# A change to a kernel

A Trainium2 kernel in raw Bass. Each change is traced through the code before it is run; then its result is given, and at the end why.

## The inputs

From the reference program:

~~~python
D_MODEL = 1024
BATCH = 1
SEQ = 256
DEPTH = 2
N_A_LAYERS = DEPTH // 2
N_B_LAYERS = DEPTH - N_A_LAYERS
D_FF = 2816
EPS = 1e-6
NEG = -1e30
M_HEADS = 8
M_DV = D_MODEL // M_HEADS
M_DQK = M_DV // 2
M_CHUNK = 64
N_QH = 16
N_KVH = 4
HEAD_DIM = 64
CMP_BLOCK = 32
CMP_STRIDE = 16
CMP_HIDDEN = 256
SEL_BLOCK = 64
SEL_TOPK = 16
WINDOW = 512
Q_BLOCK = 64
FORCE_SCORE = 1e4
N_MIXERS = 4
BLOCK_Q = 128
LN_EPS = 1e-5
RMS_EPS = 1e-6
DN_ALPHA = (2 * DEPTH) ** 0.25
DN_BETA = (8 * DEPTH) ** -0.25
ROPE_THETA = 500000.0
ROPE_FRACTION = 4
FOX_HEADS = 8
FOX_HEAD_DIM = D_MODEL // FOX_HEADS
DSA_HEADS = 8
DSA_HEAD_DIM = D_MODEL // DSA_HEADS
DSA_ROPE_DIM = DSA_HEAD_DIM // ROPE_FRACTION
DSA_NOPE_DIM = DSA_HEAD_DIM - DSA_ROPE_DIM
DSA_KV_RANK = 128
IDX_HEADS = 8
IDX_DIM = 64
IDX_ROPE_DIM = IDX_DIM // ROPE_FRACTION
TOPK_MAX = 256
RWKV_HEAD_DIM = 64
RWKV_HEADS = D_MODEL // RWKV_HEAD_DIM
RWKV_DECAY_LORA = 64
RWKV_AAA_LORA = 64
RWKV_GN_EPS = 64e-5
RET_HEADS = 4
def setup_inputs(seed=0):
    out = dict(first_inputs(seed))
    for name, value in second_inputs(seed + 1).items():
        if name != "x":
            out[name + "_2"] = value
    return out
def setup_inputs(seed=0):
    import zlib
    import numpy as np
    out = dict(_drawn_inputs(seed))
    spreads = {}
    factors = {'ffn_norm': 2.954,
     'a_g_head': 5.048,
     'kv_norm': 8.0,
     'cmp_pe': 8.0,
     'k_norm': 8.0,
     'b_q_norm': 8.0,
     'dsa_kv_norm_g_2': 8.0}
    for name, (base, spread) in spreads.items():
        noise = np.random.default_rng([zlib.crc32(name.encode()), seed]).standard_normal(out[name].shape)
        drawn = base * np.exp(spread * noise) if base else spread * noise
        out[name] = jnp.asarray(drawn.astype(out[name].dtype))
    for name, factor in factors.items():
        out[name] = (out[name] * factor).astype(out[name].dtype)
    return out
~~~

## The kernel

This version passes the check below. Parts that the changes do not touch are left out, as marked.

~~~python
from contextlib import ExitStack
import numpy as np
import concourse.bass as bass
from concourse import mybir
F32 = mybir.dt.float32
F32R = mybir.dt.float32r
U32 = mybir.dt.uint32
I32 = mybir.dt.int32
ALU = mybir.AluOpType
ACT = mybir.ActivationFunctionType
AX = mybir.AxisListType.X
P = 128
D = 1024
T = 256
KT = D // P
# ... lines 16 to 18 left out
NI = FF // FC
# ... lines 20 to 22 left out
BIG = 1e30
# ... lines 24 to 26 left out
HEADS = 8
QH, KVH, HD = 16, 4, 64
NCMP = 15
C_ID = 0
# ... lines 31 to 71 left out
def program(nc, a, out):
    A_CHUNK, B_CHUNK = "A", "B"
    stages = {
        "mlstm": (a["a_w_in"][0], [(A_CHUNK, 2048, 16), (A_CHUNK, 2064, 512), (A_CHUNK, 2576, 512),
# ... lines 76 to 84 stand in the diff
    order = ["ffn0", "mlstm", "mlstm_out", "ffn1", "kv", "ffn2", "nsa", "nsa_out", "ffn3",
             "fox", "fox_out", "dsa", "dsa_out"]
    outs = {"mlstm_out": a["a_w_out"][0], "nsa_out": a["b_w_out"][0], "fox_out": a["fox_w_out_2"],
            "dsa_out": a["dsa_w_out_2"]}
    first_piece, first_chunk, pieces = {}, {}, []
    n_chunks = 0
    for name in order:
        first_piece[name] = len(pieces)
        first_chunk[name] = n_chunks
        if name.startswith("ffn"):
            pieces += [None] * (3 * NI + (4 if name == "ffn2" else 0))
        elif name in outs:
# ... lines 97 to 103 left out
    with ExitStack() as ctx:
# ... lines 105 to 108 left out
        PS = ctx.enter_context(nc.psum_tensor("PS", [P, 8, 512], F32))
# ... lines 110 to 114 left out
        XH = sb("XH", [P, KT, T], F32R)
        XL = sb("XL", [P, KT, T], F32R)
# ... lines 117 to 138 left out
        nmin = sb("nmin", [P, 96])
        zsum = sb("zsum", [P, 96])
        rz = sb("rz", [P, 96])
# ... lines 142 to 144 left out
        arena = sb("arena", [P, AW])
# ... lines 146 to 149 left out
        ident = con[:, C_ID:C_ID + P]
# ... lines 151 to 154 left out
        def carve(start, *sizes):
            views, at = [], start
# ... lines 157 to 189 left out
        MIX = AW - 4096
        t_S, t_PT = carve(MIX, 2048, 2048)
# ... lines 192 to 201 left out
        t_S = t_S.rearrange("p (b j s) -> p b j s", b=2, j=4)
        t_PT = t_PT.rearrange("p (b s j t) -> p b s j t", b=2, s=2, j=4)
# ... lines 204 to 208 left out
        f_qT, f_kT, f_v, f_gate, d_sel = carve(0, 2048, 2048, 2048, 2048, 384)
        f_qT = f_qT.rearrange("p (k t) -> p k t", k=KT)
        f_kT = f_kT.rearrange("p (k t) -> p k t", k=KT)
        f_v = f_v.rearrange("p (s d) -> p s d", s=NT)
        f_gate = f_gate.rearrange("p (k t) -> p k t", k=KT)
        f_cm = xs[:, :, :].rearrange("p t d -> p (t d)").rearrange("p (h s) -> p h s", h=HEADS)
        z_mix = scr[:, :].rearrange("p (k t) -> p k t", k=KT)
# ... lines 216 to 235 left out
        lo_done = sem("lo_done")
        used = sem("used")
# ... lines 238 to 248 left out
        x_ready = sem("x_ready")
# ... lines 250 to 256 left out
        acc_done = sem("acc_done")
        h_part = sem("h_part")
        chunk_ps = sem("chunk_ps")
        chunk_act = sem("chunk_act")
        chunk_dve = sem("chunk_dve")
# ... lines 262 to 273 left out
        s_ready = sem("s_ready")
        masked = sem("masked")
        expd = sem("expd")
        scaled = sem("scaled")
        pt_ps = sem("pt_ps")
        pt_act = sem("pt_act")
        pt_dve = sem("pt_dve")
        pv_done = sem("pv_done")
        z_raw = sem("z_raw")
        z_hi = sem("z_hi")
        z_ready = sem("z_ready")
# ... lines 285 to 311 left out
        def x_at(name, t, k):
            if name in whole_banks:
                return x_base[name] + 2 * t + k // 4 + 1
            return x_base[name] + 8 * t + k + 1
# ... lines 316 to 333 left out
        unit0 = {"nsa": 0, "fox": 16, "dsa": 20}
# ... lines 335 to 338 left out
        zstage = {"nsa": 0, "fox": 1, "dsa": 2}
# ... lines 340 to 348 left out
        def piece_end(stage):
            later = [p for p in first_piece.values() if p > first_piece[stage]]
            return min(later) if later else NP
# ... lines 352 to 356 left out
        def cmp_piece(kv):
            return first_piece["ffn2"] + in_piece(2, cmp_after[kv]) + 2
        def out_of(f, i):
            return 3 * i + 4 + inserted(f, i + 2) if i < NI - 1 else 3 * i + 2 + inserted(f, NI)
        def turn_bank(name, t, w):
            if name == "mlstm_out":
                return 4 + 2 * t + w
# ... lines 364 to 371 stand in the diff
        def second_tiles(u):
            return sum(unit_t[:u + 1])
        O_ps = PS[:, 6:8, :].rearrange("p b (k t) -> p (b k) t", t=P)
        acc_ps = PS[:, 0:4, :].rearrange("p (t w) n -> p t w n", t=NT)
        block = ctx.enter_context(nc.Block())
        @block.sync
        def _(sp):
            sp.dma_start(h[:, 1, :], a["x"][0, P:T, :]).then_inc(x_in[1], 16)
            def free_slot(p):
                if p >= SLOTS:
                    sp.wait_ge(used, p - SLOTS + 1)
            for name in order:
                p0 = first_piece[name]
# ... lines 385 to 471 left out
        def _(pe):
            mm, tr = nc.tensor.matmul, nc.tensor.transpose
# ... lines 474 to 477 left out
            def product(o, terms, start, stop):
                for i, (xh, xl, wh, wl) in enumerate(terms):
                    mm(o, xl, wh, start=start and i == 0, stop=False, skip_group_check=True)
                    mm(o, xh, wl, start=False, stop=False, skip_group_check=True)
                for i, (xh, _, wh, _) in enumerate(reversed(terms)):
                    last = mm(o, xh, wh, start=False, stop=stop and i == len(terms) - 1, skip_group_check=True)
                return last
            def parts(p, k):
                return (whi[:, p % SLOTS, :].rearrange("p (k n) -> p k n", k=k),
                        wlo[:, p % SLOTS, :].rearrange("p (k n) -> p k n", k=k))
# ... lines 488 to 520 left out
            def out_piece(p, k0, XHs, XLs, first, last_piece, then=None, between=None):
                wh, wl = parts(p, 2)
# ... lines 523 to 536 left out
            def ffn(f, during=None):
                name = f"ffn{f}"
                p0, n0 = first_piece[name], f * NI
                def first_half(t):
                    banks = []
                    for half in range(2):
                        wh, wl = parts(p0 + half, 4)
# ... lines 544 to 558 left out
                def in_products(i, t):
# ... lines 560 to 564 left out
                    for half in range(2):
                        if t == 0:
                            pe.wait_ge(lo_done, p + half + 1)
                        wh, wl = parts(p + half, 4)
# ... lines 569 to 581 left out
                def out_step(i, between=None):
                    p = p0 + out_of(f, i)
                    pe.wait_ge(gl_done, n0 + i + 1)
                    pe.wait_ge(lo_done, p + 1)
# ... lines 586 to 589 left out
                if f == 0:
                    pe.wait_ge(params_in, 16 * 9)
                    tr(PS[:, 7, 0:R_ALL], rowsb[0:R_ALL, :], con[0:R_ALL, 0:R_ALL]).then_inc(par_ps, 1)
# ... lines 593 to 602 left out
                in_half(NI - 1, 0)
                in_half(NI - 1, 1)
                out_step(NI - 2, lambda: turn_g(NI - 1))
                out_step(NI - 1)
# ... lines 607 to 615 stand in the diff
                whole = n * KT <= PIECE
                ps = [(end - 1, 8)] if whole else [(end - 2, 4), (end - 1, 4)]
                pe.wait_ge(lo_done, end)
                if c == 0:
                    banks = []
                    for w in range(2):
                        wh, wl = parts_n(end - 1, 8, n) if whole else parts_n(end - 2 + w, 4, n)
                        k0 = 4 * w if whole else 0
                        banks.append((w, [(4 * w + k, wh[:, k0 + k, :], wl[:, k0 + k, :]) for k in range(4)]))
                    for t in range(NT):
                        o = PS[:, b0 + t, 0:n]
# ... lines 627 to 630 left out
                        for w, ks in banks:
# ... lines 632 to 634 left out
                            if t == 1 and (w == 1 or not whole):
                                last.then_inc(used, 1)
                    return
                tiles = range(NT) if kind == A_CHUNK else range(n // P)
                for m in tiles:
                    for i, (p, kn) in enumerate(ps):
                        wh, wl = parts_n(p, kn, n)
# ... lines 642 to 645 left out
                        else:
                            o = PS[:, b0 + m // 2, (m % 2) * T:(m % 2) * T + T]
                            cols = slice(m * P, m * P + P)
                            terms = [(wh[:, k, cols], wl[:, k, cols], XH[:, kn * i + k, :], XL[:, kn * i + k, :])
                                     for k in range(kn)]
                        last = product(o, terms, start=i == 0, stop=i == len(ps) - 1)
                        if m == tiles[-1]:
                            last.then_inc(used, 1)
                        if m == tiles[len(tiles) // 2 - 1] and i == len(ps) - 1:
                            last.then_inc(chunk_ps, 1)
                    if m == 0 and then:
                        for w in range(2):
                            turn_h(then, 0, w)
# ... lines 659 to 684 stand in the diff
                            for w in range(2):
                                turn_h(then_turns[name], 0, w)
            def side(name):
                k = side_no[name]
# ... lines 689 to 694 left out
            def attend(stage, scores, values, finish=None):
                todo, u0 = units[stage], unit0[stage]
                def score(i):
                    t, g, b = todo[i]
                    u, w = u0 + i, P * (todo[i][0] + 1)
                    if i >= 2:
                        pe.wait_ge(masked, 4 * (u - 1))
                    bank = PS[:, 2 * (u % 2):2 * (u % 2) + 2, :].rearrange("p b n -> p (b n)")
                    for j in range(4):
                        last = scores(bank[:, place(j, w):place(j, w) + w], t, g, b, j, w)
                    last.then_inc(s_ready, 1)
                def turn_p(i):
                    u, t = u0 + i, todo[i][0]
                    pe.wait_ge(scaled, 4 * (u + 1))
                    if u:
                        pe.wait_ge(pt_act, u)
                    if second_tiles(u - 1) and u:
                        pe.wait_ge(pt_dve, second_tiles(u - 1))
                    for s in range(t + 1):
                        for j in range(4):
                            last = tr(PS[:, 4 + s, j * P:j * P + P], t_S[:, u % 2, j, s * P:s * P + P], ident)
                    last.then_inc(pt_ps, 1)
                def value(i):
                    u, (t, g, b) = u0 + i, todo[i]
                    pe.wait_ge(pt_act, u + 1)
                    if t:
                        pe.wait_ge(pt_dve, second_tiles(u))
                    if i and todo[i - 1][0] != t:
                        if finish:
                            finish(0)
                        pe.wait_ge(z_ready, 2 * zstage[stage] + 1)
                    values(t, g, b, t_PT[:, u % 2, :, :, :]).then_inc(pv_done, 1)
                score(0)
                for i in range(len(todo)):
                    if i + 1 < len(todo):
                        score(i + 1)
                    if i:
# ... lines 732 to 737 stand in the diff
                        for s in range(t + 1):
                            last = mm(O_ps[:, 4 * g + j, :], V(s, 4 * g + j), PT[:, s, j, :],
                                      start=s == 0, stop=s == t, skip_group_check=True)
                    return last
                return values
            pe.wait_ge(id_in, 16)
            pe.wait_ge(par_in, 16)
            tr(PS[:, 5, 0:32], rowsb[0:32, :], con[0:32, 0:32]).then_inc(par_ps, 1)
# ... lines 746 to 753 left out
            pe.wait_ge(chunk_act, first_chunk["mlstm"] + 1)
            pe.wait_ge(chunk_dve, first_chunk["mlstm"] + 1)
# ... lines 756 to 827 left out
            def blocks(kv):
                o = side(f"c{kv}")
                pe.wait_ge(side_src, src_no[f"c{kv}"])
                for i in range(2):
                    p = cmp_piece(kv) + i
                    pe.wait_ge(lo_done, p + 1)
                    wh, wl = parts(p, 8)
# ... lines 835 to 905 left out
            def n_values(t, g, b, PT):
                if b == 0:
                    for jj in range(2):
                        mm(O_ps[:, 2 * g + jj, :], VB[:, g, jj, :], n_cpT[:, t, g, :], start=jj == 0, stop=False,
                           skip_group_check=True)
                for s in range(t + 1):
                    for par_ in range(2):
                        last = mm(O_ps[64 * par_:64 * par_ + 64, 2 * g:2 * g + 2, :],
                                  VTS[:, b, s, HD * g:HD * g + HD], PT[:, s, par_:4:2, :], start=False,
                                  stop=b == 1 and s == t, skip_group_check=True)
                return last
# ... lines 917 to 951 stand in the diff
                if t == 1:
                    for w in range(2):
                        turn_h("dsa", 1, w)
                for c in range(3):
                    n, end = stages["dsa"][1][c][2], chunk_end("dsa", c)
                    whole = n * KT <= PIECE
                    if t == 0:
                        pe.wait_ge(lo_done, end)
                    for i, (p, kn) in enumerate([(end - 1, 8)] if whole else [(end - 2, 4), (end - 1, 4)]):
                        wh, wl = parts_n(p, kn, n)
                        pe.wait_ge(x_ready, x_at("dsa", t, kn * i + kn - 1))
# ... lines 963 to 965 left out
                        if t == 1:
                            last.then_inc(used, 1)
# ... lines 968 to 1036 left out
            def uv(t):
                pe.wait_ge(ol_ready, t + 1)
                for hh in range(HEADS):
                    last = mm(O_ps[:, hh, :], d_wuv[:, hh, :], d_ol[:, hh, :], start=True, stop=True,
                              skip_group_check=True)
                last.then_inc(uv_done, 1)
# ... lines 1043 to 1045 left out
        def _(act):
# ... lines 1047 to 1049 left out
            def link(ins):
                steps[0] += 1
                ins.then_inc(act_step, 1)
                act.wait_ge(act_step, steps[0])
# ... lines 1054 to 1056 left out
            def split_to(p_end):
                for p in range(split[0], min(p_end, NP)):
                    hi(p, pieces[p][1] if pieces[p] else PIECE)
                split[0] = max(split[0], min(p_end, NP))
# ... lines 1061 to 1066 left out
            def x_hi(name, t):
                for w in range(2):
                    act.wait_ge(turned, 4 * turns.index(name) + 2 * t + w + 1)
                    if name in gains:
                        for k in range(4):
                            last = A(XH[:, 4 * w + k, t * P:t * P + P], PS[:, turn_bank(name, t, w), k * P:k * P + P], ACT.Identity,
                                     scale=par[:, gains[name] + 4 * w + k:gains[name] + 4 * w + k + 1])
# ... lines 1074 to 1090 left out
            def ffn(f, during=None):
                p0, n0 = first_piece[f"ffn{f}"], f * NI
                def exps(t, i):
                    if t == 0:
                        act.wait_ge(a_ready, n0 + i + 1)
                    else:
                        act.wait_ge(used, p0 + in_piece(f, i) + 2)
                    A(ffe[:, t, :], PS[:, 4 + t, 0:FC], ACT.Sigmoid, scale=rn[:, t:t + 1]).then_inc(exp_done, 1)
                def g_hi(i):
                    act.wait_ge(g_turned, n0 + i + 1)
                    to = GHz if i == NI - 1 else GH
                    A(to[:, :, :].rearrange("p k t -> p (k t)"), PS[:, 6, :], ACT.Copy).then_inc(gh_done, 1)
                for i in range(NI):
# ... lines 1104 to 1110 left out
                    split_to(p + AHEAD + 2)
                    exps(1, i)
                    if during:
                        during(i, 1)
                    if i:
                        split_to(p + AHEAD + 3)
# ... lines 1117 to 1123 stand in the diff
                return bank_of(stage, c, 0)
            def side(name):
                act.wait_ge(side_ps, made(side_no[name]))
                return side_bank(name)
            def two(x):
                return x.rearrange("p (m t) -> p m t", m=2)
            def attend(stage, finish):
                todo, u0 = units[stage], unit0[stage]
                def exps(i):
                    u, w = u0 + i, P * (todo[i][0] + 1)
                    for j in range(4):
                        c = 4 * u + j
                        act.wait_ge(masked, c + 1)
                        A(t_S[:, u % 2, j, 0:w], t_S[:, u % 2, j, 0:w], ACT.Exp, scale=-1.0, bias=nmin[:, c:c + 1],
                          accum_out=zsum[:, c:c + 1]).then_inc(expd, 1)
                exps(0)
                for i in range(len(todo)):
                    if i + 1 < len(todo):
                        exps(i + 1)
                    act.wait_ge(pt_ps, u0 + i + 1)
                    A(t_PT[:, (u0 + i) % 2, 0, :, :].rearrange("p j t -> p (j t)"), PS[:, 4, :], ACT.Copy)\
                        .then_inc(pt_act, 1)
# ... lines 1146 to 1151 stand in the diff
                    A(XH[:, :, t * P:t * P + P], z_mix, ACT.Copy).then_inc(z_hi, 1)
                return finish
            act.dma_start(ident, a["con"][:, C_ID:C_ID + P]).then_inc(id_in, 16)
            act.dma_start(rowsb[R_FFN:R_FFN + 32, :], a["ffn_norm"].rearrange("l s (k p) -> (l s k) p", p=P))\
# ... lines 1156 to 1160 left out
            split_to(1)
# ... lines 1162 to 1171 left out
            A(m_g[:, 0, :], o[:, 0:16], ACT.Identity, scale=rn[:, 0:1]).then_inc(chunk_act, 1)
            for c in (1, 2):
                o = even_bank("mlstm", c)
                A(m_og[:, 0, 512 * (c - 1):512 * c], o, ACT.Identity, scale=rn[:, 0:1]).then_inc(chunk_act, 1)
# ... lines 1176 to 1191 left out
            def decay(j):
                o = side(f"m_M{j}")
                act.wait_ge(side_dve, looks(side_no["m_a"], "dve"))
                for i in range(2):
                    hh = 2 * j + i
                    A(m_E[:, hh, 0:T], o[:, i * T:i * T + T], ACT.Sigmoid, scale=-1.0, bias=m_a[:, 0, hh:hh + 1])
                    last = A(m_E[:, hh, T:384], o[:, i * T + P:i * T + T], ACT.Sigmoid, scale=-1.0,
                             bias=m_a[:, 1, hh:hh + 1])
# ... lines 1200 to 1208 left out
            for hh in range(HEADS):
                for t in range(NT):
                    act.wait_ge(m_out, 2 * hh + t + 1)
                    last = A(m_E[:, hh, t * P:t * P + P], xs[:, t, hh * P:hh * P + P], ACT.Square,
                             accum_out=ss[:, 8 * t + hh:8 * t + hh + 1])
# ... lines 1214 to 1274 left out
            for c in (0, 1):
                o = even_bank("nsa", c)
                A(xs[:, 0, 512 * c:512 * c + 512], o, ACT.Identity, scale=rn[:, 0:1]).then_inc(chunk_act, 1)
            o = even_bank("nsa", 2)
            A(n_gt[:, 0, :], o[:, 0:48], ACT.Identity, scale=rn[:, 0:1]).then_inc(chunk_act, 1)
            act.wait_ge(chunk_act, first_chunk["nsa"] + 3)
            act.wait_ge(chunk_dve, first_chunk["nsa"] + 3)
# ... lines 1282 to 1287 left out
            A(n_cs, n_cs, ACT.Exp, scale=-1.0).then_inc(cs_exp, 1)
            act.wait_ge(cs_ps, 3)
            A(n_cpT[:, 0, :, :].rearrange("p g q -> p (g q)"), PS[:, 4, :], ACT.Copy).then_inc(cs_exp, 1)
            def n_finish(t, u):
                act.wait_ge(pv_done, u)
                A(XH[:, :, t * P:t * P + P], O_ps, ACT.Copy).then_inc(z_hi, 1)
            attend("nsa", n_finish)
            turn("ffn3", "nsa_out")
            ffn(3)
            turn("fox")
# ... lines 1298 to 1324 stand in the diff
                    .then_inc(by_act, 1)
            def dsa_even(c, dst):
                act.wait_ge(chunk_ps, first_chunk["dsa"] + c + 1)
                A(dst, PS[:, dsa_bank(c, 0), 0:dst.shape[1]], ACT.Copy).then_inc(chunk_act, 1)
            split_to(piece_end("fox_out") + AHEAD - 1)
            deviation("ln0", 0)
            x_hi("dsa", 0)
            split_to(piece_end("fox_out") + AHEAD)
# ... lines 1333 to 1339 left out
            A(d_wukT[:, 0:4, :].rearrange("p h c -> p (h c)"), o, ACT.Copy).then_inc(side_act, 1)
            o = even_bank("dsa", 3)
            A(xs[:, 0, 0:512], o, ACT.Copy).then_inc(chunk_act, 1)
            o = side("qi0")
            A(d_qiT[:, 0:2, :], two(o), ACT.Copy).then_inc(side_act, 1)
            o = even_bank("dsa", 4)
            A(xs[:, 0, 512:1024], o, ACT.Copy).then_inc(chunk_act, 1)
# ... lines 1347 to 1373 left out
        def _(dve):
# ... lines 1375 to 1377 left out
            def link(ins):
                steps[0] += 1
                ins.then_inc(dve_step, 1)
                dve.wait_ge(dve_step, steps[0])
# ... lines 1382 to 1385 left out
            def split_to(p_end):
                for p in range(split[0], min(p_end, NP)):
                    lo(p, pieces[p][1] if pieces[p] else PIECE)
                split[0] = max(split[0], min(p_end, NP))
# ... lines 1390 to 1426 left out
            def two(x):
                return x.rearrange("p (m t) -> p m t", m=2)
# ... lines 1429 to 1453 left out
            def ffn(f, during=None):
                p0, n0 = first_piece[f"ffn{f}"], f * NI
# ... lines 1456 to 1470 left out
                for i in range(NI):
# ... lines 1472 to 1480 left out
                    if i:
                        split_to(p + AHEAD + 3)
                    if f == 0 and i == 0:
                        dve.wait_ge(par_ps, 2)
                        V.tensor_copy(par[:, 32:R_ALL], PS[:, 7, 32:R_ALL]).then_inc(par_ready, 1)
                        dve.wait_ge(par_ready, 2)
                        link(V.tensor_scalar(qgain[:, :], par[:, R_QN:R_QN + 1], -float(HD) ** -0.5, None, ALU.mult))
                    g_lo(i)
# ... lines 1489 to 1495 stand in the diff
                return bank_of(stage, c, 1)
            def side(name):
                dve.wait_ge(side_ps, made(side_no[name]))
                return side_bank(name)
            def attend(stage, masks, finish, gate=None):
                todo, u0 = units[stage], unit0[stage]
                def mask(i):
                    (t, g, b), u = todo[i], u0 + i
                    w = P * (t + 1)
                    dve.wait_ge(s_ready, u + 1)
                    if u >= 2:
                        dve.wait_ge(pt_ps, u - 1)
                    bank = PS[:, 2 * (u % 2):2 * (u % 2) + 2, :].rearrange("p b n -> p (b n)")
                    for j in range(4):
                        V.tensor_tensor_reduce(t_S[:, u % 2, j, 0:w], bank[:, place(j, w):place(j, w) + w], masks(t, g, j), 1.0, BIG * 4,
                                               ALU.add, ALU.min, nmin[:, 4 * u + j:4 * u + j + 1]).then_inc(masked, 1)
                def scale(i):
                    (t, g, b), u = todo[i], u0 + i
                    w = P * (t + 1)
                    r = rz[:, 4 * u:4 * u + 4]
                    dve.wait_ge(expd, 4 * u + 4)
                    link(V.reciprocal(r, zsum[:, 4 * u:4 * u + 4]))
                    if gate:
                        link(V.tensor_tensor(r, r, gate(t, g, b), ALU.mult))
                    for j in range(4):
                        V.tensor_scalar(t_S[:, u % 2, j, 0:w], t_S[:, u % 2, j, 0:w], rz[:, 4 * u + j:4 * u + j + 1],
                                        None, ALU.mult).then_inc(scaled, 1)
                mask(0)
                for i in range(len(todo)):
                    if i + 1 < len(todo):
                        mask(i + 1)
                    scale(i)
                    if todo[i][0]:
                        dve.wait_ge(pt_ps, u0 + i + 1)
                        V.tensor_copy(t_PT[:, (u0 + i) % 2, 1, :, :].rearrange("p j t -> p (j t)"), PS[:, 5, :])\
                            .then_inc(pt_dve, 1)
# ... lines 1532 to 1537 stand in the diff
                    .then_inc(z_ready, 1)
            def layer_norm(name, i, t):
                for w in range(2):
                    sums_done(f"{name}_out", f"ln{i}", t, w)
                    part = h[:, t, 512 * w:512 * w + 512]
                    last = V.scalar_tensor_tensor(out=part, in0=part, scalar=ALPHA, in1=acc_ps[:, t, w, :],
                                                  op0=ALU.mult, op1=ALU.add,
                                                  accum_out=lns[:, 2 * t + w:2 * t + w + 1])
                link(last)
                shift = lns[:, 4 + t:5 + t]
                link(V.tensor_tensor(shift, lns[:, 2 * t:2 * t + 1], lns[:, 2 * t + 1:2 * t + 2], ALU.add))
# ... lines 1549 to 1557 left out
                for w in range(2):
                    cols = slice(512 * w, 512 * w + 512)
                    V.scalar_tensor_tensor(out=h[:, t, cols], in0=xs[:, t, cols], scalar=rr[:, 0:1],
                                           in1=LNB[:, 1, cols], op0=ALU.mult, op1=ALU.add).then_inc(h_part, 1)
# ... lines 1562 to 1829 left out
            def n_finish(t, u):
                low_of_z("nsa", t, O_ps)
            attend("nsa", lambda t, g, j: caus[:, P * (1 - t):2 * P], n_finish,
                   lambda t, g, b: n_gt[:, t, QH * (b + 1) + 4 * g:QH * (b + 1) + 4 * g + 4])
            split_to(piece_end("nsa_out") + AHEAD - 1)
            update_and_turn("nsa_out", 1.0)
            ffn(3)
# ... lines 1837 to 1879 stand in the diff
                x_lo("dsa", 0, w)
            layer_norm("fox", 0, 1)
            split_to(piece_end("fox_out") + AHEAD)
            for w in range(2):
                x_lo("dsa", 1, w)
            for c, dst in ((0, d_ckr[:, 1, 0:160]), (1, d_kiwi[:, 1, 0:72]), (2, d_qi[:, 1, :])):
                dve.wait_ge(used, chunk_end("dsa", c))
                V.tensor_copy(dst, PS[:, dsa_bank(c, 1), 0:dst.shape[1]]).then_inc(chunk_dve, 1)
            split_to(chunk_end("dsa", 2) + AHEAD)
            o = side("wuk1")
            V.tensor_copy(d_wukT[:, 4:8, :].rearrange("p h c -> p (h c)"), o).then_inc(side_dve, 1)
            dve.wait_ge(chunk_act, first_chunk["dsa"] + 3)
            dve.wait_ge(chunk_dve, first_chunk["dsa"] + 3)
# ... lines 1893 to 1991 left out
def kernel(**inputs):
# ... lines 1993 to 2003 left out
    args["con"] = nc.dram_tensor("con_dram", arr.shape, F32, kind="ExternalInput").ap()
# ... lines 2005 to 2008 left out
~~~

## The check

Each version is built for the chip and then run in the instruction-level simulator with its race detector on. The run must end, and the outputs must be finite and agree with the reference within bounds. A version can fail by a data race, a semaphore race, a deadlock, NaN or inf, wrong values, a read of memory that it has not written, or a refusal by the build. The simulator fills memory that was never written with NaN and refuses most reads of bytes that still belong to an earlier tile.

## Change 1, to the kernel above

~~~diff
--- before.py
+++ after.py
@@ -76,9 +76,9 @@
                                    (A_CHUNK, 1024, 512), (A_CHUNK, 1536, 512), (B_CHUNK, 0, 512), (B_CHUNK, 512, 512)]),
         "kv": (a["kv_w"], [(A_CHUNK, 0, 512), (A_CHUNK, 512, 512), (A_CHUNK, 1024, 512)]),
         "nsa": (a["b_w_in"][0], [(A_CHUNK, 0, 512), (A_CHUNK, 512, 512), (A_CHUNK, 1024, 48)]),
-        "fox": (a["fox_w_in_2"], [(A_CHUNK, 2736, 344), (B_CHUNK, 3080, 512), (B_CHUNK, 3592, 512),
-                                  (A_CHUNK, 2048, 344), (A_CHUNK, 2392, 344), (B_CHUNK, 0, 512), (B_CHUNK, 512, 512),
-                                  (B_CHUNK, 1024, 512), (B_CHUNK, 1536, 512)]),
+        "fox": (a["fox_w_in_2"], [(A_CHUNK, 2736, 344), (A_CHUNK, 2048, 344), (A_CHUNK, 2392, 344), (B_CHUNK, 3080, 512),
+                                  (B_CHUNK, 0, 512), (B_CHUNK, 512, 512), (B_CHUNK, 1024, 512), (B_CHUNK, 1536, 512),
+                                  (B_CHUNK, 3592, 512)]),
         "dsa": (a["dsa_w_in_2"], [(A_CHUNK, 1024, 160), (A_CHUNK, 1696, 72), (A_CHUNK, 1184, 512),
                                   (A_CHUNK, 0, 512), (A_CHUNK, 512, 512), (B_CHUNK, 1768, 512), (B_CHUNK, 2280, 512)]),
     }
@@ -364,8 +364,12 @@
             return w if t and name != "dsa" else 6 + w
         def dsa_bank(c, t):
             return (4, 5, 0)[c] if t == 0 else c + 1
-        def chunk_bank(c):
-            return 4 - 2 * (c % 3)
+        def chunk_bank(stage, c):
+            return 2 if (stage, c) in (("fox", 8), ("dsa", 5)) else 4 - 2 * (c % 3)
+        def score_bank(i):
+            return PS[:, i, :] if i < 2 else PS[:, 2 * i - 4:2 * i - 2, :].rearrange("p b n -> p (b n)")
+        def score_at(i, j):
+            return P * j if i < 2 else place(j, T)
         def place(j, w):
             return 512 * (j % 2) + w * (j // 2)
         index_parts = [(0, (0, 2, 4, 6)), (0, (1, 3, 5, 7)), (1, (0, 2)), (1, (4, 6)), (1, (1, 3)), (1, (5, 7))]
@@ -607,9 +611,12 @@
             def chunk(stage, c, then=None):
                 kind, _, n = stages[stage][1][c]
                 q = first_chunk[stage] + c
-                b0 = chunk_bank(c)
+                b0 = chunk_bank(stage, c)
                 end = chunk_end(stage, c)
                 if c >= 3:
+                    if (stage, c) == ("fox", 8):
+                        pe.wait_ge(chunk_act, q)
+                        pe.wait_ge(chunk_dve, q)
                     evicted = q - 1 if stage == "dsa" and c < 5 else q - 2
                     pe.wait_ge(chunk_act, evicted)
                     pe.wait_ge(chunk_dve, evicted)
@@ -659,26 +666,28 @@
             def parts_n(p, k, n):
                 return (whi[:, p % SLOTS, 0:k * n].rearrange("p (k n) -> p k n", k=k),
                         wlo[:, p % SLOTS, 0:k * n].rearrange("p (k n) -> p k n", k=k))
+            def out_part(name, t, i):
+                p = first_piece[name] + i
+                if t == 0:
+                    pe.wait_ge(lo_done, p + 1)
+                if name == "mlstm_out":
+                    pe.wait_ge(x_ready, x_at(name, t, 2 * i + 1))
+                wh, wl = parts(p, 2)
+                for w in range(2):
+                    last = product(acc_ps[:, t, w, :],
+                                   [(XH[:, 2 * i + k, t * P:t * P + P], XL[:, 2 * i + k, t * P:t * P + P],
+                                     wh[:, k, 512 * w:512 * w + 512], wl[:, k, 512 * w:512 * w + 512])
+                                    for k in range(2)], start=i == 0, stop=i == 3)
+                    if t == 1 and w == 1:
+                        last.then_inc(used, 1)
+                    elif i == 3:
+                        last.then_inc(acc_done, 1)
             def out_stage(name, between=None):
-                p0 = first_piece[name]
                 for t in range(NT):
                     if name != "mlstm_out":
                         pe.wait_ge(z_ready, 2 * zstage[name[:3]] + t + 1)
                     for i in range(4):
-                        if t == 0:
-                            pe.wait_ge(lo_done, p0 + i + 1)
-                        if name == "mlstm_out":
-                            pe.wait_ge(x_ready, x_at(name, t, 2 * i + 1))
-                        wh, wl = parts(p0 + i, 2)
-                        for w in range(2):
-                            last = product(acc_ps[:, t, w, :],
-                                           [(XH[:, 2 * i + k, t * P:t * P + P], XL[:, 2 * i + k, t * P:t * P + P],
-                                             wh[:, k, 512 * w:512 * w + 512], wl[:, k, 512 * w:512 * w + 512])
-                                            for k in range(2)], start=i == 0, stop=i == 3)
-                            if t == 1 and w == 1:
-                                last.then_inc(used, 1)
-                            elif i == 3:
-                                last.then_inc(acc_done, 1)
+                        out_part(name, t, i)
                         if t == 0 and i == 1 and between:
                             between()
                         if t == 1 and i == 2 and name in then_turns:
@@ -732,6 +741,63 @@
                         value(i - 1)
                     turn_p(i)
                 value(len(todo) - 1)
+            def attend_four(stage, scores, values, fill, uv=None):
+                u0, name = unit0[stage], f"{stage}_out"
+                def score(i):
+                    t, g = i // 2, i % 2
+                    w = P * (t + 1)
+                    if t:
+                        pe.wait_ge(masked, 4 * (u0 + 2))
+                        pe.wait_ge(chunk_dve, first_chunk[stage] + len(stages[stage][1]))
+                    for j in range(4):
+                        at = score_at(i, j)
+                        last = scores(score_bank(i)[:, at:at + w], t, g, 0, j, w)
+                    last.then_inc(s_ready, 1)
+                def turn_p(i):
+                    u, t = u0 + i, i // 2
+                    pe.wait_ge(scaled, 4 * (u + 1))
+                    if t:
+                        pe.wait_ge(pt_act, u)
+                    if i == 3:
+                        pe.wait_ge(pt_dve, second_tiles(u - 1))
+                    for s in range(t + 1):
+                        for j in range(4):
+                            bank = 4 + s if t else 4 + i
+                            last = tr(PS[:, bank, j * P:j * P + P], t_S[:, u % 2, j, s * P:s * P + P], ident)
+                    last.then_inc(pt_ps, 1)
+                def value(i):
+                    u, t, g = u0 + i, i // 2, i % 2
+                    pe.wait_ge(pt_act, u + 1)
+                    if t:
+                        pe.wait_ge(pt_dve, second_tiles(u))
+                    values(t, g, 0, t_PT[:, u % 2, :, :, :]).then_inc(pv_done, 1)
+                for i in range(2):
+                    score(i)
+                fill()
+                for i in range(2):
+                    turn_p(i)
+                for i in range(2):
+                    value(i)
+                score(2)
+                if uv:
+                    uv(0)
+                score(3)
+                pe.wait_ge(z_ready, 2 * zstage[stage] + 1)
+                pe.wait_ge(masked, 4 * (u0 + 3))
+                out_part(name, 0, 0)
+                turn_p(2)
+                turn_p(3)
+                out_part(name, 0, 1)
+                value(2)
+                value(3)
+                out_part(name, 0, 2)
+                if uv:
+                    uv(1)
+                out_part(name, 0, 3)
+                pe.wait_ge(z_ready, 2 * zstage[stage] + 2)
+                pe.wait_ge(masked, 4 * (u0 + 4))
+                for i in range(4):
+                    out_part(name, 1, i)
             def per_head_values(V):
                 def values(t, g, b, PT):
                     for j in range(4):
@@ -917,35 +983,34 @@
             attend("nsa", n_scores, n_values)
             out_stage("nsa_out")
             ffn(3)
-            for c in range(3):
-                chunk("fox", c)
+            chunk("fox", 0)
+            chunk("fox", 1)
             pe.wait_ge(chunk_act, first_chunk["fox"] + 1)
             pe.wait_ge(chunk_dve, first_chunk["fox"] + 1)
             o = side("f_rows")
             for t in range(NT):
                 last = tr(o[0:HEADS, t * P:t * P + P], f_f[:, t, :], ident)
             last.then_inc(side_ps, 1)
+            chunk("fox", 2)
             chunk("fox", 3)
-            chunk("fox", 4)
             pe.wait_ge(side_src, src_no["f_cum"])
             rows_of_heads("f_C0", grow[3], 0)
             rows_of_heads("f_C1", grow[3], 1)
-            chunk("fox", 5)
+            chunk("fox", 4)
             rows_of_heads("f_C2", grow[3], 2)
             rows_of_heads("f_C3", grow[3], 3)
-            for c in range(6, 9):
+            for c in range(5, 8):
                 chunk("fox", c)
-            pe.wait_ge(chunk_act, first_chunk["fox"] + 9)
-            pe.wait_ge(chunk_dve, first_chunk["fox"] + 9)
+            pe.wait_ge(chunk_act, first_chunk["fox"] + 8)
+            pe.wait_ge(chunk_dve, first_chunk["fox"] + 8)
             def f_scores(o, t, g, b, j, w):
                 last = mm(o, f_qT[:, 4 * g + j, t * P:t * P + P], f_kT[:, 4 * g + j, 0:w], start=True, stop=t == 1,
                           skip_group_check=True)
                 if t == 0:
                     last = mm(o, ident, caus[:, P:2 * P], start=False, stop=True, skip_group_check=True)
                 return last
-            attend("fox", f_scores,
-                   per_head_values(lambda s, hh: f_v[:, s, hh * P:hh * P + P]))
-            out_stage("fox_out")
+            attend_four("fox", f_scores, per_head_values(lambda s, hh: f_v[:, s, hh * P:hh * P + P]),
+                        lambda: chunk("fox", 8))
             for w in range(2):
                 turn_h("dsa", 0, w)
             for t in range(NT):
@@ -1117,7 +1182,7 @@
                     g_hi(i)
                 split_to(p + AHEAD + 4)
             def bank_of(stage, c, odd):
-                return PS[:, chunk_bank(c) + odd, :]
+                return PS[:, chunk_bank(stage, c) + odd, :]
             def even_bank(stage, c):
                 split_to(chunk_end(stage, c) + AHEAD)
                 act.wait_ge(chunk_ps, first_chunk[stage] + c + 1)
@@ -1146,6 +1211,18 @@
                     if i and todo[i - 1][0] != todo[i][0]:
                         finish(0, u0 + i)
                 finish(1, u0 + len(todo))
+            def exps_four(stage, i):
+                u, w = unit0[stage] + i, P * (i // 2 + 1)
+                for j in range(4):
+                    c = 4 * u + j
+                    act.wait_ge(masked, c + 1)
+                    A(t_S[:, u % 2, j, 0:w], t_S[:, u % 2, j, 0:w], ACT.Exp, scale=-1.0, bias=nmin[:, c:c + 1],
+                      accum_out=zsum[:, c:c + 1]).then_inc(expd, 1)
+            def first_of_pt(stage, i):
+                u = unit0[stage] + i
+                act.wait_ge(pt_ps, u + 1)
+                A(t_PT[:, u % 2, 0, :, :].rearrange("p j t -> p (j t)"), PS[:, 4 + i if i < 2 else 4, :], ACT.Copy)\
+                    .then_inc(pt_act, 1)
             def z_parts(stage):
                 def finish(t, _):
                     act.wait_ge(z_raw, 2 * (zstage[stage] - 1) + t + 1)
@@ -1298,27 +1375,39 @@
             o = even_bank("fox", 0)
             A(f_f[:, 0, :], o[:, 336:344], ACT.Copy)
             A(f_v[:, 0, 688:1024], o[:, 0:336], ACT.Copy).then_inc(chunk_act, 1)
+            o = even_bank("fox", 1)
+            A(f_v[:, 0, 0:344], o[:, 0:344], ACT.Copy).then_inc(chunk_act, 1)
             def silu_sigmoid(stage, c, m):
                 o = even_bank(stage, c)
                 A(f_gate[:, m:m + 2, :], two(o), ACT.Sigmoid)
                 act.wait_ge(used, chunk_end(stage, c))
                 A(f_gate[:, m + 2:m + 4, :], two(bank_of(stage, c, 1)), ACT.Sigmoid).then_inc(chunk_act, 1)
-            silu_sigmoid("fox", 1, 0)
-            silu_sigmoid("fox", 2, 4)
             o = side("f_rows")
             A(grow[1], o[0:HEADS, 0:T], ACT.Identity, bias=bif[:, 2:3]).then_inc(side_act, 1)
             log_forget(1)
-            for c in (3, 4):
+            o = even_bank("fox", 2)
+            A(f_v[:, 0, 344:688], o[:, 0:344], ACT.Copy).then_inc(chunk_act, 1)
+            silu_sigmoid("fox", 3, 0)
+            for c in (4, 5):
                 o = even_bank("fox", c)
-                A(f_v[:, 0, 344 * (c - 3):344 * (c - 3) + 344], o[:, 0:344], ACT.Copy).then_inc(chunk_act, 1)
-            for c in (5, 6):
+                A(f_qT[:, 4 * (c - 4):4 * (c - 4) + 2, :], two(o), ACT.Copy, scale=-float(P) ** -0.5)\
+                    .then_inc(chunk_act, 1)
+            for c in (6, 7):
                 o = even_bank("fox", c)
-                A(f_qT[:, 4 * (c - 5):4 * (c - 5) + 2, :], two(o), ACT.Copy, scale=-float(P) ** -0.5)\
-                    .then_inc(chunk_act, 1)
-            for c in (7, 8):
-                o = even_bank("fox", c)
-                A(f_kT[:, 4 * (c - 7):4 * (c - 7) + 2, :], two(o), ACT.Copy).then_inc(chunk_act, 1)
-            attend("fox", z_parts("fox"))
+                A(f_kT[:, 4 * (c - 6):4 * (c - 6) + 2, :], two(o), ACT.Copy).then_inc(chunk_act, 1)
+            split_to(first_piece["fox_out"] + 3)
+            exps_four("fox", 0)
+            exps_four("fox", 1)
+            silu_sigmoid("fox", 8, 4)
+            first_of_pt("fox", 0)
+            first_of_pt("fox", 1)
+            fox_parts = z_parts("fox")
+            fox_parts(0, 0)
+            exps_four("fox", 2)
+            exps_four("fox", 3)
+            first_of_pt("fox", 2)
+            first_of_pt("fox", 3)
+            fox_parts(1, 0)
             def deviation(name, t):
                 act.wait_ge(for_act, for_act_no[f"{name}{t}"])
                 A(scr[:, :], h[:, t, :], ACT.Square, bias=lns[:, 4 + t:5 + t], accum_out=ss[:, t:t + 1])\
@@ -1489,7 +1578,7 @@
                 split_to(p + AHEAD + 4)
                 update_and_turn(f"ffn{f}", 0.5)
             def bank_of(stage, c, odd):
-                return PS[:, chunk_bank(c) + odd, :]
+                return PS[:, chunk_bank(stage, c) + odd, :]
             def odd_bank(stage, c):
                 split_to(chunk_end(stage, c) + AHEAD)
                 dve.wait_ge(used, chunk_end(stage, c))
@@ -1532,6 +1621,26 @@
                     if i and todo[i - 1][0] != todo[i][0]:
                         finish(0, u0 + i)
                 finish(1, u0 + len(todo))
+            def mask_four(stage, i, mask):
+                u, w = unit0[stage] + i, P * (i // 2 + 1)
+                dve.wait_ge(s_ready, u + 1)
+                dve.wait_ge(pt_ps, u - 1)
+                for j in range(4):
+                    at = score_at(i, j)
+                    V.tensor_tensor_reduce(t_S[:, u % 2, j, 0:w], score_bank(i)[:, at:at + w], mask(i // 2, i % 2, j),
+                                           1.0, BIG * 4, ALU.add, ALU.min, nmin[:, 4 * u + j:4 * u + j + 1])\
+                        .then_inc(masked, 1)
+            def scale_four(stage, i):
+                u, w = unit0[stage] + i, P * (i // 2 + 1)
+                dve.wait_ge(expd, 4 * u + 4)
+                link(V.reciprocal(rz[:, 4 * u:4 * u + 4], zsum[:, 4 * u:4 * u + 4]))
+                for j in range(4):
+                    V.tensor_scalar(t_S[:, u % 2, j, 0:w], t_S[:, u % 2, j, 0:w], rz[:, 4 * u + j:4 * u + j + 1],
+                                    None, ALU.mult).then_inc(scaled, 1)
+            def second_of_pt(stage, i):
+                u = unit0[stage] + i
+                dve.wait_ge(pt_ps, u + 1)
+                V.tensor_copy(t_PT[:, u % 2, 1, :, :].rearrange("p j t -> p (j t)"), PS[:, 5, :]).then_inc(pt_dve, 1)
             def low_of_z(stage, t, z):
                 dve.wait_ge(z_hi, 2 * zstage[stage] + t + 1)
                 V.tensor_tensor(XL[:, :, t * P:t * P + P], z, XH[:, :, t * P:t * P + P].bitcast(F32), ALU.subtract)\
@@ -1837,43 +1946,61 @@
             o = odd_bank("fox", 0)
             V.tensor_copy(f_f[:, 1, :], o[:, 336:344])
             V.tensor_copy(f_v[:, 1, 688:1024], o[:, 0:336]).then_inc(chunk_dve, 1)
+            o = odd_bank("fox", 1)
+            V.tensor_copy(f_v[:, 1, 0:344], o[:, 0:344]).then_inc(chunk_dve, 1)
             def silu_gate(stage, c, m):
                 split_to(chunk_end(stage, c) + AHEAD)
                 dve.wait_ge(chunk_act, first_chunk[stage] + c + 1)
                 g = f_gate[:, m:m + 4, :]
-                b0 = chunk_bank(c)
+                b0 = chunk_bank(stage, c)
                 V.tensor_tensor(g, g, PS[:, b0:b0 + 2, :].rearrange("p b (m t) -> p (b m) t", m=2), ALU.mult)\
                     .then_inc(chunk_dve, 1)
-            silu_gate("fox", 1, 0)
-            silu_gate("fox", 2, 4)
             log_forget(1, "f_rows")
             V.tensor_copy(grow[3], grow[2]).then_inc(side_src, 1)
-            for c in (3, 4):
-                o = odd_bank("fox", c)
-                V.tensor_copy(f_v[:, 1, 344 * (c - 3):344 * (c - 3) + 344], o[:, 0:344]).then_inc(chunk_dve, 1)
+            o = odd_bank("fox", 2)
+            V.tensor_copy(f_v[:, 1, 344:688], o[:, 0:344]).then_inc(chunk_dve, 1)
+            silu_gate("fox", 3, 0)
             def gate_sums(j):
                 o = two(side(f"f_C{j}"))
                 V.tensor_tensor(f_cm[:, 2 * j:2 * j + 2, :], o, caus.unsqueeze(1).to_broadcast([P, 2, T]), ALU.add)\
                     .then_inc(side_dve, 1)
             gate_sums(0)
             gate_sums(1)
-            for c in (5, 6):
+            for c in (4, 5):
                 o = odd_bank("fox", c)
-                V.tensor_scalar(f_qT[:, 4 * (c - 5) + 2:4 * (c - 5) + 4, :], two(o), -float(P) ** -0.5, None, ALU.mult)\
+                V.tensor_scalar(f_qT[:, 4 * (c - 4) + 2:4 * (c - 4) + 4, :], two(o), -float(P) ** -0.5, None, ALU.mult)\
                     .then_inc(chunk_dve, 1)
-                if c == 5:
+                if c == 4:
                     gate_sums(2)
                     gate_sums(3)
-            for c in (7, 8):
+            for c in (6, 7):
                 o = odd_bank("fox", c)
-                V.tensor_copy(f_kT[:, 4 * (c - 7) + 2:4 * (c - 7) + 4, :], two(o)).then_inc(chunk_dve, 1)
+                V.tensor_copy(f_kT[:, 4 * (c - 6) + 2:4 * (c - 6) + 4, :], two(o)).then_inc(chunk_dve, 1)
+            split_to(first_piece["fox_out"] + 3)
             def gated_z(stage, t):
                 V.tensor_tensor(z_mix, O_ps, f_gate[:, :, t * P:t * P + P], ALU.mult).then_inc(z_raw, 1)
                 low_of_z(stage, t, z_mix)
-            def f_finish(t, u):
-                dve.wait_ge(pv_done, u)
-                gated_z("fox", t)
-            attend("fox", lambda t, g, j: f_cm[:, 4 * g + j, 0:P * (t + 1)], f_finish)
+            def raw_z(stage, t):
+                V.tensor_tensor(z_mix, O_ps, f_gate[:, :, t * P:t * P + P], ALU.mult).then_inc(z_raw, 1)
+            def f_mask(t, g, j):
+                return f_cm[:, 4 * g + j, 0:P * (t + 1)]
+            mask_four("fox", 0, f_mask)
+            mask_four("fox", 1, f_mask)
+            scale_four("fox", 0)
+            scale_four("fox", 1)
+            silu_gate("fox", 8, 4)
+            dve.wait_ge(pv_done, unit0["fox"] + 2)
+            raw_z("fox", 0)
+            mask_four("fox", 2, f_mask)
+            low_of_z("fox", 0, z_mix)
+            mask_four("fox", 3, f_mask)
+            scale_four("fox", 2)
+            scale_four("fox", 3)
+            second_of_pt("fox", 2)
+            second_of_pt("fox", 3)
+            dve.wait_ge(pv_done, unit0["fox"] + 4)
+            raw_z("fox", 1)
+            low_of_z("fox", 1, z_mix)
             split_to(piece_end("fox_out") + AHEAD - 1)
             layer_norm("fox", 0, 0)
             for w in range(2):
~~~

### Trace

1. The hunks in order.
- `stages["fox"]`: nine chunks reordered. Columns 2736, 2048, 2392 (344 wide) come first, then gate 3080, q, q, k, k, with gate 3592 last.
- `chunk_bank(stage, c)`: ("fox", 8) and ("dsa", 5) move from bank 0 to bank 2. `score_bank` and `score_at` are new.
- `chunk`: an extra wait for ("fox", 8).
- `out_part`: lifted out of `out_stage`.
- `attend_four` on PE: uses s_ready, scaled, pt_ps, pv_done and banks 0 to 7.
- PE fox body: side products move earlier, and chunk 8 becomes the fill.
- ACT: `exps_four`, `first_of_pt` and a new eviction order.
- DVE: `mask_four`, `scale_four`, `second_of_pt`, `raw_z` and a new order.

2. Do the columns still land in the right places? V starts at column 2048. Chunk 0 goes to `f_v[:, t, 688:1024]` (2736-2048=688) plus 8 forget columns, chunk 1 to 0:344, chunk 2 to 344:688. Gate 3080 goes to m=0 and gate 3592 to m=4. q is chunks 4 and 5 with `c - 4`; k is chunks 6 and 7 with `c - 6`. All 1024 columns of each are covered on both engines.

3. Banks of the fox chunks 0..8 are 4,2,0,4,2,0,4,2,2. With base F, chunk 3 waits F+1 (chunk 0 out), chunk 4 waits F+2 (chunk 1 out), chunk 5 F+3, chunk 6 F+4, chunk 7 F+5. Chunk 8 shares bank 2 with chunk 7, and `evicted = q - 2` alone would be too weak. The new `pe.wait_ge(chunk_act, q)` and its `chunk_dve` twin demand F+8, so chunk 7 is out.

4. Counts: ACT increments chunk_act for 0, 1, 2, 3, 4, 5, 6, 7, 8 in that order, and DVE does the same. `silu_gate("fox", 3, 0)` waits F+4 and `silu_gate("fox", 8, 4)` waits F+9; both match.

5. Could the earlier f_rows product stall? Of the chunk evictions, it waits for chunk 0's only. ACT evicts chunk 1 and then takes f_rows, and PE issues chunk 1 before it. The f_cum wait stands after PE's chunk 3, which of the chunk evictions needs only F+1. DVE raises side_src before evicting chunk 2, so no cycle appears. The sides keep their relative order; `side_bank` and the waits in PE's `side` are left out.

6. First trips of `attend_four`, u0=16. Score 0 fills bank 0 at columns 0,128,256,384, and score 1 fills bank 1. Each start=True clears the whole bank's bits, but the earlier head's two products are complete by then, so its data stays. This is the whole-bank clearing that the Trainium skill's "PSUM — Partial Sum Buffer" describes. The banks are free, since PE waited F+8 on both engines. `mask_four` waits pt_ps 15 and 16, freeing the two t_S slots.

7. Fill and weights: chunk 8 needs both its pieces split. Both engines run `split_to(first_piece["fox_out"] + 3)` before the exps and masks. That asks for slots reaching five pieces past chunk 7's end. SLOTS is left out, so the bound cannot be computed here. The number does cover `out_part(name, 0, 0)` to `(0, 2)`, which PE meets before its last value work is consumed. `out_part(name, 0, 3)` follows value(3), and both engines call `split_to` again before it, in `silu_gate("fox", 8, 4)` and, through `even_bank`, in `silu_sigmoid("fox", 8, 4)`.

8. turn_p(0) writes bank 4 and turn_p(1) bank 5, with no wait on pt_act. Who used them last? Chunk 6, evicted before the scores. ACT reads `4 + i`, matching. value(0) waits pt_act 17 and value(1) waits 18. They write O_ps banks 6 and 7 after the F+8 waits, which follow DVE's four gate_sums in its own order.

9. Middle trip: DVE waits pv_done 18 (16 from nsa plus two) and `raw_z` gives z_raw 1. ACT's `fox_parts(0, 0)` waits 2*(1-1)+0+1=1, writes XH and raises z_hi to 3; `low_of_z` waits 3 and raises z_ready to 3. May XH be overwritten while chunk 8 reads it? pv_done 18 comes after chunk 8 on PE, and matmuls complete in program order by "TensorE: Matmul & The Clock Gate", so no.

10. score(2) writes banks 0 and 1 after masked 72 and chunk_dve F+9. score(3) writes banks 2 and 3, where chunk 8 was, under the same wait. DVE runs mask 2 before low_of_z(0). Its s_ready 19 depends on silu_gate 8, which is earlier on DVE, so no cycle forms.

11. Output of tile 0 uses acc banks 0 and 1 after masked 76 (mask 2 has read them). turn_p(2) waits scaled 76 and pt_act 18, so banks 4 and 5 are both copied. turn_p(3) waits pt_act 19 and `second_tiles(18)`; DVE supplies that with `second_of_pt("fox", 2)`, which needs pt_ps 19 only. scale 3 needs exps 3, and ACT runs that before its copies. value(2) overwrites O_ps bank 6 after z_ready 3, so raw_z(0) has read it.

12. Last trip: pv_done 20, z_raw 2, z_hi 4, z_ready 4. z_mix is rewritten only after low_of_z(0), which itself waited for ACT's read through z_hi. Tile 1 writes banks 2 and 3 after masked 80. acc_done rises three times and used four times, as in the removed loop. Whether `then_turns` names fox_out is left out; the explicit `turn_h("dsa", 0, w)` after it suggests it does not.

13. Is dsa touched? Chunk 4 lies in banks 2 and 3, and chunk 5 now does too. `evicted` for c=5 stays q-2, so the base plus 3 covers chunks 0..2 only. The special wait names fox alone. Therefore chunk 5's own waits do not order it behind the eviction of chunk 4. PE's code between them is in the left-out lines 968 to 1036. A wait there on work that ACT and DVE do after evicting chunk 4 would order it; without one, this is a PSUM race. The printed lines do not settle it. Chunk 6 in bank 4 waits base+4, so chunk 3 is out.

14. Operands: every new instruction uses forms already legal in shape. DVE takes at most one PSUM tensor input, and `raw_z` pairs PSUM with SBUF. Same-engine reads after writes go through `link` (the reciprocal) or through z_hi.

15. Weighing: the fox rewrite closes at every place, and its semaphores end at the values that dsa expects. The riskiest new access is dsa chunk 5 over chunk 4's banks, which only unseen lines could order. The riskiest one visible is fox chunk 8 over chunk 7, closed by `pe.wait_ge(chunk_act, q)`. The forecast is a pass with real doubt; a failure would most likely be a race on banks 2 and 3.

Verdict before the run: it passes the check (chance of passing: 57 in 100).

### Result

The version failed with a data race.

~~~text
RaceCondition: Single-core race (core 0)
READ(arena) without proper synchronization with prior op WRITE(arena) which is DVE instruction #1170, but this READ is only synchronized with DVE instructions through #1168.
Prior Instruction I-11479 : DVE TensorTensor wait:S[chunk_act]>=22 out=[dt.float32@arena_set+7168:[[12672, 128], [1, 1024]]] in=[dt.float32@arena_set+7168:[[12672, 128], [1, 1024]], dt.float32@PS_set+1024:[[4096, 128], [1, 1024]]] op=AluOpType.mult  update:S[chunk_dve]++1
Current Instruction I-11481 : DVE TensorTensor wait:S[pv_done]>=18 out=[dt.float32@scr_set:[[1024, 128], [1, 1024]]] in=[dt.float32@PS_set+3072:[[4096, 128], [1, 1024]], dt.float32@arena_set+6144:[[12672, 128], [256, 8], [1, 128]]] op=AluOpType.mult  update:S[z_raw]++1
~~~

## Trying a fix

The message pairs two DVE instructions in `arena`. The prior write, #1170, is `silu_gate("fox", 8, 4)`: `f_gate` starts at 6144, and m=4 adds 4*256, giving 7168. The read is `raw_z("fox", 0)`, over all eight slices from 6144. Its wait, `pv_done` 18, reaches DVE only through #1168. PE's values never wait for chunk 8's `chunk_dve`. Formerly PE waited for all nine chunks before the scores; the change moved the last gate behind `scale_four` and lowered that wait to eight, so step 14's claim about same-engine reads misses this pair. The multiply must wait for the gate's own increment, F+9, on DVE. Waiting in PE's values would serve too, but would hold up value products that need no gate. `raw_z("fox", 1)` stands behind the same wait.

~~~diff
--- before.py
+++ after.py
@@ -1991,4 +1991,5 @@
             silu_gate("fox", 8, 4)
             dve.wait_ge(pv_done, unit0["fox"] + 2)
+            dve.wait_ge(chunk_dve, first_chunk["fox"] + 9)
             raw_z("fox", 0)
             mask_four("fox", 2, f_mask)
~~~

The ninth fox `chunk_dve` increment is attached to the gate's write, so the multiply can no longer start before it has landed. Since `silu_gate("fox", 8, 4)` is already earlier on DVE, the wait adds no cycle and changes no count. The later masks, z parts and output products appear ordered. The doubt left is dsa chunk 5, now in chunk 4's banks 2 and 3, whose ordering rests on left-out lines; a race there could have been hidden. Chance of passing: 77 in 100.

The patched version passed the check.

The run confirms the cure: the added `chunk_dve` wait orders the gate's write before `raw_z`. The patched version was not run on a chip. One clause of the cause is too wide: "PE's values never wait for chunk 8's `chunk_dve`" holds for tile 0 only, since `score(2)` takes that wait ahead of tile 1's values.

## Why change 1 failed

The deciding rule is in the Trainium skill's "VectorE: DVE Perf Modes": DVE queue order does not make a read after a write safe. Before the change, PE's wait for every fox gate stood ahead of `attend`, so each later `pv_done` carried those writes with it.

The stale tail measured there, behind a tile write, is about 32 bf16 columns. Here the writer's last 128 elements are token columns that tile 0 does not read, so harm on a chip is unclear and not run.

The trace in hindsight. Step 14 is false: "Same-engine reads after writes go through `link` (the reciprocal) or through z_hi." The gate's write and its reader use neither. Step 9 took pv_done 18 as the order for `raw_z` and asked only about XH, not who last wrote `f_gate`.

The printed code showed the gap. In `attend_four`, `pe.wait_ge(chunk_dve, first_chunk[stage] + len(stages[stage][1]))` stands under `if t:`, while the values of tile 0 come before `score(2)`. Step 10 even named the F+9 wait, but used it only for the score banks. Step 15's "the fox rewrite closes at every place" is therefore false as well, and the riskiest visible access was this read of `f_gate`, not fox chunk 8 over chunk 7.

Step 13's doubt about dsa chunk 5 on banks 2 and 3 concerns lines that the patched version keeps unchanged. No fault was reported there in the simulator, which does not settle the chip.

To carry over. When a producer is moved past the cross-engine wait that used to cover it, find each reader of its output, those on the producer's own engine included. Check that a wait or an explicit drain ahead of the reader implies the producer's completion, since DVE queue order does not.
